# A change to a kernel

A Trainium2 kernel in raw Bass. Each change is traced through the code before it is run; then its result is given, and at the end why.

## The inputs

From the reference program:

~~~python
D_MODEL = 2048
BATCH = 1
SEQ = 128
DEPTH = 1
DEC_BATCH = 1
DEC_SEQ = 256
PAST_LEN = 128
GRID_W = 64
HEAD_DIM = 128
Q_BLOCK = 128
EPS = 1e-6
ROPE_THETA = 10000.0
DA_HEADS = 4
DA_DH = HEAD_DIM // 2
LRU_WIDTH = 512
LRU_BLOCKS = 4
LRU_BS = LRU_WIDTH // LRU_BLOCKS
LRU_C = 8.0
CONV_W = 4
CONV_LEFT = 2
NA_HEADS = 4
NA_ROWS = 8
NA_COLS = 16
GQA_Q_HEADS = 4
GQA_KV_HEADS = 2
IN_SPLITS = (DA_HEADS * HEAD_DIM, DA_HEADS * HEAD_DIM, DA_HEADS * HEAD_DIM,
             LRU_WIDTH, LRU_WIDTH,
             NA_HEADS * HEAD_DIM, NA_HEADS * HEAD_DIM, NA_HEADS * HEAD_DIM,
             GQA_Q_HEADS * HEAD_DIM, GQA_KV_HEADS * HEAD_DIM, GQA_KV_HEADS * HEAD_DIM)
IN_WIDTH = sum(IN_SPLITS)
MIX_WIDTH = DA_HEADS * HEAD_DIM + LRU_WIDTH + NA_HEADS * HEAD_DIM + GQA_Q_HEADS * HEAD_DIM
FFN_HIDDEN = ((8 * D_MODEL // 3 + 255) // 256) * 256
kernel_name = "hybrid_diffusion_parallel_heads_step"
~~~

The reference program's inputs, by name, type and shape:

~~~text
x_prompt: float32 [1, 128, 2048]
x_sample: float32 [1, 256, 2048]
cache_diff_kv: float32 [1, 1, 2, 128, 4, 128]
state_rglru: float32 [1, 1, 2, 512]
cache_na_kv: float32 [1, 1, 2, 128, 4, 128]
cache_gqa_kv: float32 [1, 1, 2, 128, 2, 128]
c: float32 [1, 2048]
c_ctx: float32 [2048]
w_mod: float32 [1, 2048, 12288]
b_mod: float32 [1, 12288]
norm_g: float32 [1, 4, 2048]
w_in: float32 [1, 2048, 5120]
diff_lambda_w: float32 [1, 4, 64]
lru_conv_w: float32 [1, 4, 512]
lru_conv_b: float32 [1, 512]
lru_gate_w: float32 [1, 2, 2, 4, 128, 128]
lru_gate_b: float32 [1, 2, 2, 512]
lru_lambda: float32 [1, 2, 512]
na_rpb: float32 [1, 4, 15, 31]
gqa_qk_g: float32 [1, 2, 128]
w_out: float32 [1, 2048, 2048]
w_ffn_in: float32 [1, 2048, 11264]
w_ffn_out: float32 [1, 5632, 2048]
~~~

## The kernel

This version passes the check below. Parts that the changes do not touch are left out, as marked.

~~~python
from contextlib import ExitStack
import numpy as np
import concourse.bass as bass
from concourse import mybir
F32 = mybir.dt.float32
F32R = mybir.dt.float32r
ALU = mybir.AluOpType
ACT = mybir.ActivationFunctionType
AX_X = mybir.AxisListType.X
P = 128
D = 2048
CTX, LAT = 128, 256
TB = (CTX + LAT) // P
T = CTX + LAT
KD = D // P
NC = 512
KG = 4
HD = 128
IN_W = 5120
IN_N = IN_W // NC
FFN = 5632
FFN_N = FFN // NC
FK = FFN // P
MOD_N = 6 * D // NC
EPS = 1e-6
LAM_INIT = 0.8 - 0.6 * 1.0
GRID_W = 64
BX, DQ, BG, DK, DV, AQ, AK, AV, CQ, CK, CV = 0, 512, 1024, 1536, 1792, 2048, 2560, 3072, 3584, 4096, 4608
IN_BLOCKS = [3, 8, 4, 9, 0, 1, 2, 5, 6, 7]
RAW = 6
RING = 2
HK = KG // 2
KH = KD // 2
KG2 = FK // KG
EARLY = 4
IN_STEPS = IN_N * KG
# ... lines 37 to 43 stand in the diff
    if s < IN_STEPS:
        return ("in",) + in_step(s)
    if s < STEPS:
# ... lines 47 to 65 stand in the diff
N_TILES = len(PLAN)
TILE = {key: t for t, key in enumerate(PLAN)}
GEMM_NO, MOD_NO = {}, {}
# ... lines 69 to 75 stand in the diff
UNITS = [(kind, h, tb) for kind, h in HEADS for tb in range(TB)]
NU = len(UNITS)
A0, C0 = 12, 24
FIRST_GAP = 87
def attention_gaps():
# ... lines 81 to 83 left out
    gaps[base - 2].append((2, "K", 0))
    gaps[base - 1].append((2, "Q", 0))
    for hd, (kind, h) in enumerate(HEADS):
        if kind == "A":
# ... lines 88 to 90 left out
        for tb in range(TB):
            u = TB * hd + tb
            gaps[base + s_at[tb]].append((3, "S", u))
            gaps[base + p_at[tb]].append((1, "P", u))
            gaps[base + v_at[tb]].append((0, "V", u))
        if hd + 1 < len(HEADS):
            if HEADS[hd + 1] not in (("D", 1), ("D", 3)):
                gaps[base + 1].append((2, "K", hd + 1))
# ... lines 99 to 102 left out
    for h in range(4):
        conv[TB * IN_STEPS + h] = ("D", h)
        conv[TB * IN_STEPS + 18 + h] = ("A", h)
# ... lines 106 to 108 left out
for _g in sorted(GAPS):
    for _task in GAPS[_g]:
        if _task[0] in ("P", "K", "Q"):
            T_NO[_task] = len(T_LIST)
            T_LIST.append(_task)
CONV_NO = {_key: _i for _i, (_g, _key) in enumerate(sorted(CONV.items()))}
A_SCALE = {TB * IN_STEPS + 14 + _h: _h for _h in range(4)}
K_SLOT = [0, 0, 1, 1] + [hd % 2 for hd in range(4, 12)]
# ... lines 117 to 119 left out
NA_OFF = 3
NA_RHO = 7
PADW = 48 + 31 + 48
# ... lines 123 to 128 stand in the diff
    RW0 = X0 + TB * D * 4
    HI0 = RW0 + RAW * KG * NC * 4
    H0 = HI0 + RING * KG * NC * 4
    U0 = H0 + 2 * KD * T * 4
    P0 = U0 + FK * T * 4
    def at(name, shape, off, dt=F32):
        return nc.alloc_sbuf_tensor_at(name, shape, dt, offset=base + off)
    x_sb = at("x_sb", [P, TB, D], X0)
    xT = at("xT", [P, KD, T], X0)
# ... lines 138 to 148 left out
    qT = [at(f"qT{s}", [P, T], X0 + 4096 + s * 1536) for s in range(2)]
    pT = at("pT", [P, T], X0 + 7168)
    pb = [at(f"pb{s}", [P, T], X0 + 8704 + s * 1536) for s in range(2)]
    kvA = at("kvA", [P, 2, 512], X0 + 11776)
    kvD = at("kvD", [P, 2, 256], U0 + 55296)
    nabias = at("nabias", [P, 4, 2, 4, GRID_W], U0 + 12288)
    kvC = at("kvC", [P, 2, 512], U0 + 20480)
    rows_st = at("rows_st", [8, P], X0 + 15872)
    raw = at("raw", [P, RAW, KG, NC], RW0)
    whi = at("whi", [P, 2 * RING, HK * NC], HI0, F32R)
    wlo = at("wlo", [P, 2 * RAW, HK * NC], RW0, F32R)
    h_hi = at("h_hi", [P, KD, T], H0, F32R)
    h_lo = at("h_lo", [P, KD, T], H0 + KD * T * 4, F32R)
    j_hi = [at(f"j_hi{s}", [P, KG, T], H0 + s * 12288, F32R) for s in range(2)]
    j_lo = [at(f"j_lo{s}", [P, KG, T], H0 + s * 12288 + 6144, F32R) for s in range(2)]
    y2 = at("y2", [P, TB, D], H0 + KD * T * 4)
    ppad = at("ppad", [GRID_W, 4 * NA_RHO, PADW], H0 + 34816)
    sq = at("sq", [P, KD, T], U0)
    xnT = at("xnT", [P, KD, T], U0 + 12288)
    ysq = at("ysq", [P, 4 * TB, NC], U0 + 12288)
# ... lines 169 to 174 stand in the diff
    rows2 = at("rows2", [P, P], U0 + 57856)
    silu = at("silu", [P, 2, 2, KD], U0 + 58368)
    U = at("U", [P, IN_N, TB, NC], U0)
    pool_t = at("pool_t", [P, 768], U0 + 61440)
    gw = at("gw", [P, 4, P], U0 + 64512)
# ... lines 180 to 185 stand in the diff
    pc2 = at("pc2", [P, P], P0 + 1536)
    modc = at("modc", [P, 96, 2], P0 + 2048)
    stat = at("stat", [P, 2 * KD + 30], P0 + 2816)
    modrow = at("modrow", [P, NC], P0 + 3072)
    diag = at("diag", [P, KG, P], P0 + 3072)
# ... lines 191 to 206 left out
    with ExitStack() as ctx:
        ps = [ctx.enter_context(nc.psum_tensor(f"ps{b}", [P, NC], F32)) for b in range(8)]
        sem = lambda name: ctx.enter_context(nc.semaphore(name))
        raw_in = [sem(f"raw_in{s}") for s in range(RAW)]
        w_hi, w_lo, w_used, m_used = sem("w_hi"), sem("w_lo"), sem("w_used"), sem("m_used")
        par_in, par2_in, x_in, tab_in = sem("par_in"), sem("par2_in"), sem("x_in"), sem("tab_in")
        xp_zero = sem("xp_zero")
        sp_a, sp_e = sem("sp_a"), sem("sp_e")
        par_t, par_cp = sem("par_t"), sem("par_cp")
        silu_t, stat_ok = sem("silu_t"), sem("stat_ok")
        sq_done, rs_done, xn_done = sem("sq_done"), sem("rs_done"), sem("xn_done")
        sq_sum, ms_ps, ms_ok, dg3_ok, rb_ps = sem("sq_sum"), sem("ms_ps"), sem("ms_ok"), sem("dg3_ok"), sem("rb_ps")
        xt_ps = sem("xt_ps")
        h_f, h_hs, h_ls = sem("h_f"), sem("h_hs"), sem("h_ls")
        stat_z, mod_row, mod_tr = sem("stat_z"), sem("mod_row"), sem("mod_tr")
        mod_col, acc_ps, part_a, part_d, u_done, y_done = (sem(n) for n in ("mod_col", "acc_ps", "part_a", "part_d", "u_done", "y_done"))
        l_setup, gw_in = sem("l_setup"), sem("gw_in")
        l_tr, l_xp, l_xc = sem("l_tr"), sem("l_xp"), sem("l_xc")
        l_gate, l_tanh, l_q, l_a, l_tq = sem("l_gate"), sem("l_tanh"), sem("l_q"), sem("l_a"), sem("l_tq")
        l_s, l_mu = sem("l_s"), sem("l_mu")
        l_g1, l_g2, l_gg, l_y = sem("l_g1"), sem("l_g2"), sem("l_gg"), sem("l_y")
        dch, pch = sem("dch"), sem("pch")
        rpb_w, bias_in, bias_ok, nd_sq = sem("rpb_w"), sem("bias_in"), sem("bias_ok"), sem("nd_sq")
        kvd_in, kva_in, kvc_in = sem("kvd_in"), sem("kva_in"), sem("kvc_in")
        lam_p, lam_e, lam_ok = sem("lam_p"), sem("lam_e"), sem("lam_ok")
        rope_ok, mb_hi, mb_lo = sem("rope_ok"), sem("mb_hi"), sem("mb_lo")
        st_t, st_cp = sem("st_t"), sem("st_cp")
        sc_ps, mx, ex, pr = sem("sc_ps"), sem("mx"), sem("ex"), sem("pr")
        t_ps, t_cp, pv_ps, o_ev = sem("t_ps"), sem("t_cp"), sem("pv_ps"), sem("o_ev")
        rc_ok, ss_ok, ra_ok, oa_sc = sem("rc_ok"), sem("ss_ok"), sem("ra_ok"), sem("oa_sc")
        cv_ps, cv_hi, cv_lo = sem("cv_ps"), sem("cv_hi"), sem("cv_lo")
        dg_ok, g_ps, y_part, y_add, y_cp, y_g = (sem(n) for n in ("dg_ok", "g_ps", "y_part", "y_add", "y_cp", "y_g"))
        y_sq, o_ps, x1_ok, x1_in = sem("y_sq"), sem("o_ps"), sem("x1_ok"), sem("x1_in")
        out_st, gate_ok = sem("out_st"), sem("gate_ok")
# ... lines 241 to 246 stand in the diff
            return U[:, col // NC, tb, col % NC:col % NC + w]
        def u3(col, w):
            return U[:, col // NC, :, col % NC:col % NC + w]
# ... lines 250 to 253 left out
        def vblocks(kind, h, tb):
            col = {"A": AV + h * HD, "C": CV + h * HD, "D": DV + h // 2 * HD}[kind]
            if tb == 0:
                return [u1(0, col, HD)]
            hk = h if kind != "D" else h // 2
            cache = {"A": kvA, "C": kvC, "D": kvD}[kind][:, 1, hk * HD:(hk + 1) * HD]
            return [cache, u1(1, col, HD), u1(2, col, HD)]
        def nsoft(kind):
            return 2 if kind == "A" else 1
        KBASE = {"A": 0, "C": 8, "D": 12}
        QCOL = {"A": AQ, "C": CQ, "D": DQ}
# ... lines 265 to 267 left out
        def score_bank(u, j):
            return 4 + j if UNITS[u][0] == "A" else 4 + u % 2
        def probs(u, j):
            return pb[j] if UNITS[u][0] == "A" else pb[u % 2]
        def probs_free(u):
            return T_NO["P", u - 1 if UNITS[u][0] == "A" or u == C0 else u - 2] + 1
        def used(*key):
            return 2 * GEMM_NO[TILE[key]] + 2
# ... lines 276 to 283 left out
        for st in range(STEPS):
            if st < EARLY * KG or st >= IN_STEPS or st % KG == KG - 1:
# ... lines 286 to 289 left out
        def _(sp):
            sp.dma_start(rows1[0:16, :], c.rearrange("a (k p) -> (a k) p", p=P)).then_inc(par_in, 16)
            sp.dma_start(rows1[16:32, :], c_ctx.rearrange("(k p) -> k p", p=P)).then_inc(par_in, 16)
            sp.dma_start(rows1[32:128, :], b_mod.rearrange("a (k p) -> (a k) p", p=P)).then_inc(par_in, 16)
            sp.dma_start(ident[:, :], ident_d).then_inc(par_in, 16)
            for t in range(N_TILES):
# ... lines 296 to 301 stand in the diff
                    i = GATES_AT[PLAN[t]]
                    if i:
                        sp.wait_ge(l_gate, 4 * i)
                    sp.dma_start(gw[:, :, :], gate_w.rearrange("a d g n c e -> (a n) c (d g) e")[i]).then_inc(gw_in, 16)
                sp.dma_start(raw[:, t % RAW].rearrange("p k n -> p (k n)"), wst[t]).then_inc(raw_in[t % RAW], 16)
            for tb in range(TB):
                for b in range(2):
                    part = slice(D // 2 * b, D // 2 * (b + 1))
                    sp.wait_ge(fin, 2 * tb + b + 1)
                    sp.dma_start(y_p[0, :, part] if tb == 0 else y_s[0, (tb - 1) * P:tb * P, part], x_sb[:, tb, part]).then_inc(out_st, 16)
            sp.wait_ge(out_st, 2 * TB * 16)
        @block.scalar
        def _(act):
            def hi(*key):
                t = TILE[key]
                g = GEMM_NO[t]
                act.wait_ge(raw_in[t % RAW], 16 * (t // RAW + 1))
                for b in range(2):
                    if g >= RING:
                        act.wait_ge(w_used, 2 * (g - RING) + b + 1)
                    nc.scalar.activation(whi[:, 2 * (g % RING) + b], raw[:, t % RAW, HK * b:HK * b + HK].rearrange("p k n -> p (k n)"),
# ... lines 323 to 328 left out
            def acc_ready(s, tb):
                if tb < TB - 1:
                    act.wait_ge(acc_ps, 2 * ENDS[s] + tb + 1)
                else:
                    act.wait_ge(w_used, used(*step_key(s)))
# ... lines 334 to 343 left out
            for src in (norm_g.rearrange("a j (k p) -> (a j k) p", p=P),
# ... lines 345 to 349 left out
                act.dma_start(rows2[row:row + src.shape[0], :], src).then_inc(par2_in, 16)
                row += src.shape[0]
            act.wait_ge(par_t, 1)
            nc.scalar.activation(pc1[:, :], ps[4][:, 0:128], ACT.Copy).then_inc(par_cp, 1)
# ... lines 354 to 359 stand in the diff
            nc.scalar.activation(spt[:, 8:16], spt[:, 0:8], ACT.Exp, scale=-1.0).then_inc(sp_e, 1)
            act.wait_ge(x_in, 16)
            for q in range(4):
                nc.scalar.activation(sq[:, KG * q:KG * q + KG, :], xT[:, KG * q:KG * q + KG, :], ACT.Square).then_inc(sq_done, 1)
            def h_high(ks, done, src):
                for k in ks:
                    act.wait_ge(h_f, done + k + 1)
                    nc.scalar.activation(h_hi[:, k, :], src[:, k, :], ACT.Copy).then_inc(h_hs, 1)
# ... lines 368 to 371 left out
            def lru_in(i):
# ... lines 373 to 377 left out
                nc.scalar.activation(XP[:, 2 + L0:2 + L0 + LAT], ps[4][:, CTX:T], ACT.Copy)
                nc.scalar.activation(BGT[:, 0:T], ps[5][:, 0:T], ACT.Copy).then_inc(l_xp, 1)
            def lru_tanh(i):
# ... lines 381 to 383 left out
                nc.scalar.activation(GG[:, 0:T], GT[:, 0:T], ACT.Tanh, scale=0.7978845608028654).then_inc(l_g2, 1)
            def lru_gates(i):
                for g in range(4):
                    d, kind = g % 2, g // 2
                    act.wait_ge(l_gate, i * 4 + g + 1)
                    nc.scalar.activation((RT, II)[kind][d][:, 0:LW], ps[4 + g][:, 0:LW], ACT.Tanh,
                                         bias=hb[:, i + 8 * d + 4 * kind:i + 8 * d + 4 * kind + 1],
                                         scale=0.5).then_inc(l_tanh, 1)
                lru_tanh(i)
                for d in range(2):
                    act.wait_ge(l_q, i * 2 + d + 1)
                    nc.scalar.activation(AA[d][:, 0:LW], RT[d][:, 0:LW], ACT.Exp, scale=-1.0).then_inc(l_a, 1)
                    nc.scalar.activation(TT[d][:, 0:LW], RT[d][:, 0:LW], ACT.Tanh).then_inc(l_tq, 1)
            def lru_sqrt(i):
                for d in range(2):
                    act.wait_ge(l_s, i * 2 + d + 1)
                    nc.scalar.activation(TT[d][:, 0:LW], TT[d][:, 0:LW], ACT.Sqrt, scale=2.0).then_inc(l_mu, 1)
            def norm_squares(heads, col, sl0, done):
                for a in range(TB * heads):
                    if done + a >= 6:
                        act.wait_ge(nd_sq, done + a - 5)
                    nc.scalar.activation(pool_t[:, P * ((done + a) % 6):P * ((done + a) % 6) + P], u1(a // heads, col + a % heads * HD, HD),
                                         ACT.Square, accum_out=nds[:, sl0 + a:sl0 + a + 1]).then_inc(nd_sq, 1)
            def t_out(task):
                kind, what = task
                act.wait_ge(t_ps, T_NO[task] + 1)
                if kind == "P":
# ... lines 411 to 413 left out
                    dst, w = pT[:, 0:w], w
                elif kind == "K":
# ... lines 416 to 419 left out
                    dst, w = kT[K_SLOT[what]][:, :], 4 * P
                else:
                    if what > 1:
                        act.wait_ge(sc_ps, TB * (what - 1))
                    dst, w = qT[what % 2][:, :], T
                nc.scalar.activation(dst, ps[6][:, 0:w], ACT.Copy).then_inc(t_cp, 1)
            def exponent(u):
# ... lines 427 to 432 left out
                for j in range(nsoft(kind)):
                    ins = nc.scalar.activation(probs(u, j)[:, 0:w],
                                               probs(u, j)[:, 0:w] if local else ps[score_bank(u, j)][:, 0:w], ACT.Exp,
                                               bias=negm[:, 2 * (u % 2) + j:2 * (u % 2) + j + 1],
                                               scale=1.0 if local else (0.125 if kind == "A" else HD ** -0.5),
                                               accum_out=psm[:, 2 * (u % 4) + j:2 * (u % 4) + j + 1])
                ins.then_inc(ex, 1)
            def group_out(s, tb):
# ... lines 441 to 455 left out
                elif s >= STEPS - OUT_N:
                    n = s % OUT_N
                    act.wait_ge(y_add, TB * (s - IN_STEPS - OUT_N) + tb + 1)
                    if n == 0 and tb == 0:
                        act.wait_ge(stored, 7 * 16)
                        act.wait_ge(cv_lo, 12)
                    nc.scalar.activation(ysq[:, TB * n + tb, :], y1[n][:, tb, :], ACT.Square,
                                         scale=D ** -0.5, accum_out=yss[:, 4 * tb + n:4 * tb + n + 1]).then_inc(y_sq, 1)
            def gap(s, tb):
# ... lines 465 to 473 left out
                for what, u in GAPS[g]:
                    if what == "V" and UNITS[u][0] == "A":
# ... lines 476 to 479 left out
                        nc.scalar.activation(junk[a % 3][:, :], q_of(u), ACT.Square, accum_out=ssA[:, a:a + 1]).then_inc(ss_ok, 1)
# ... lines 481 to 483 left out
                if g in CONV:
                    kind, h = CONV[g]
                    act.wait_ge(cv_ps, CONV_NO[kind, h] + 1)
                    nc.scalar.activation(h_hi[:, KBASE[kind] + h, :], ps[3][:, 0:T], ACT.Copy).then_inc(cv_hi, 1)
                if s >= STEPS - OUT_N:
                    group_out(s, tb)
            for s in range(STEPS):
                i, phase = (s - EARLY * KG) // 3, (s - EARLY * KG) % 3
                lru = 0 <= i < 4
                m, kgs = mod_tiles(s)
# ... lines 494 to 517 left out
                if s in (IN_STEPS - 2, IN_STEPS - 1):
                    act.wait_ge(w_used, used("in", IN_N - 1, 1))
# ... lines 520 to 525 left out
            def y_out(y, n, last):
                act.wait_ge(w_used, last)
                for tb in range(TB):
                    b = ps[3 * (n % 2) + tb]
                    nc.scalar.activation(y[:, tb, n * NC:(n + 1) * NC], b[:, :], ACT.Copy).then_inc(y_cp, 1)
                    ins = nc.scalar.activation(b[:, :], b[:, :], ACT.Square, scale=D ** -0.5,
                                               accum_out=yss[:, 4 * tb + n:4 * tb + n + 1])
                ins.then_inc(y_done, 1)
            gap(STEPS - 1, 2)
            for tb in range(TB):
                for b in range(2):
                    act.wait_ge(x1_ok, 2 * tb + b + 1)
                    nc.scalar.activation(dump[:, 2 * tb + b, :], x_sb[:, tb, D // 2 * b:D // 2 * (b + 1)], ACT.Square,
                                         scale=D ** -0.5, accum_out=xsh[:, 2 * tb + b:2 * tb + b + 1]).then_inc(sq_done, 1)
            hi("up", 0, 1)
            h_high(range(KD), KD, xnT)
            for f in range(FK):
# ... lines 543 to 548 stand in the diff
            for n in range(4):
                for q in range(KG2):
                    hi("down", n, q)
                    v = n * KG2 + q
# ... lines 553 to 559 stand in the diff
                    if q == 1 and n:
                        y_out(y2, n - 1, used("down", n - 1, KG2 - 1))
            act.wait_ge(w_used, used("down", 3, 1))
            act.wait_ge(g_ps, 16)
            for j in range(2):
                nc.scalar.activation(gate_sb[:, j, :], ps[7 - j][:, :], ACT.Copy).then_inc(gate_ok, 1)
            for tb in range(TB):
                act.wait_ge(o_ps, tb + 1)
                nc.scalar.activation(ysd[:, tb, :], ps[3 + tb][:, :], ACT.Square, scale=D ** -0.5,
                                     accum_out=yss[:, 4 * tb + 3:4 * tb + 4]).then_inc(y_sq, 1)
        @block.tensor
        def _(pe):
            def halves(t):
                g = GEMM_NO[t]
                for b in range(2):
                    pe.wait_ge(w_lo, 2 * g + b + 1)
                    yield b, whi[:, 2 * (g % RING) + b], wlo[:, 2 * (t % RAW) + b]
            def mod_tile(m, kg):
                t = TILE[("mod", m, kg)]
                if kg == 0 and m >= 2:
                    pe.wait_ge(mod_col, m if m >= 8 else m - 1)
                pe.wait_ge(raw_in[t % RAW], 16 * (t // RAW + 1))
# ... lines 582 to 592 left out
            def rows_tile(key, kg, bank, xh, xl, k_last):
                for b, wh, wl in halves(TILE[key]):
# ... lines 595 to 604 left out
                    ins.then_inc(w_used, 1)
# ... lines 606 to 618 left out
            def bank_freed(s, tb):
# ... lines 620 to 632 left out
                elif s <= IN_STEPS + OUT_N:
                    pe.wait_ge(y_part, TB * (s - IN_STEPS - 1) + tb + 1)
                else:
                    pe.wait_ge(y_add, TB * (s - IN_STEPS - OUT_N - 1) + tb + 1)
            def rows_ready(s, k):
                if s < IN_STEPS:
                    pe.wait_ge(h_ls, k + 1)
                elif s < IN_STEPS + OUT_N:
                    pe.wait_ge(mb_lo, k - 3)
                else:
                    pe.wait_ge(cv_lo, {3: 4, 0: 8, 2: 12}[k // KG])
            def step_tile(s, mid, gap):
# ... lines 645 to 647 left out
                first, last = alone or kg == 0, alone or kg == KG - 1
                for tb in range(TB):
# ... lines 650 to 652 left out
                    for b, wh, wl in parts:
# ... lines 654 to 662 left out
                        if tb == TB - 1:
                            ins.then_inc(w_used, 1)
# ... lines 665 to 677 left out
            pe.wait_ge(par_in, 64)
            nc.tensor.transpose(ps[4][:, 0:128], rows1[:, :], ident[:, :]).then_inc(par_t, 1)
            pe.wait_ge(par2_in, 96)
            nc.tensor.transpose(ps[5][:, 0:116], rows2[0:116, :], ident[0:116, 0:116]).then_inc(par_t, 1)
# ... lines 682 to 686 left out
            nc.tensor.matmul(ps[0][:, 0:T], ones[:, :], sq[:, 0, :], start=True, stop=True).then_inc(ms_ps, 1)
# ... lines 688 to 745 left out
            def scores(u):
# ... lines 747 to 753 left out
                for j in range(nsoft(kind)):
                    part = slice(64 * j, 64 * j + 64) if kind == "A" else slice(0, P)
# ... lines 756 to 758 left out
            def p_transposes(u):
# ... lines 760 to 765 left out
                for n in range(width(tb) // P):
                    ins = nc.tensor.transpose(ps[6][:, n * P:(n + 1) * P], probs(u, 0)[:, n * P:(n + 1) * P], ident[:, :])
# ... lines 768 to 776 left out
            def turn_back(kind, h):
                c = CONV_NO[kind, h]
                if c:
                    pe.wait_ge(cv_lo, c)
                if kind == "D":
                    pe.wait_ge(o_ev, TB * (h + 1))
                elif kind == "A":
                    pe.wait_ge(oa_sc, TB * (h + 1))
                else:
# ... lines 786 to 793 stand in the diff
            def gain_bank(idx):
                return (4 + 2 * (idx // 2 % 2) + idx % 2) if idx < 8 else 7 - idx % 2
            def gains(idx):
                pe.wait_ge(dg_ok, idx + 1)
                n = idx // 2
                if idx < 4:
                    pe.wait_ge(ex, NU)
                    pe.wait_ge(o_ev, NU)
                elif idx < 8:
# ... lines 803 to 809 stand in the diff
                    if what == "V":
                        values(n)
                    elif what == "P":
                        p_transposes(n)
                    elif what == "K":
                        keys_turn(n)
                    elif what == "Q":
                        queries_turn(n)
                    else:
# ... lines 819 to 825 stand in the diff
                if g >= TB * (STEPS - OUT_N) and g % TB < 2:
# ... lines 827 to 834 stand in the diff
                i, phase = (s - EARLY * KG + 1) // 3, (s - EARLY * KG + 1) % 3
                if 0 <= i < 4 and phase == 0:
                    lru_turn(i)
# ... lines 838 to 844 left out
            def up(k, bank, w, xs, first, last):
                return nc.tensor.matmul(ps[bank][:, 0:T], w[:, k % KH * P:(k % KH + 1) * P], xs[:, k, :], start=first, stop=last)
            def up_k(k, bank, wh, wl):
                up(k, bank, wh, h_hi, k == 0, False)
                up(k, bank, wh, h_lo, False, False)
                return up(k, bank, wl, h_hi, False, k == KD - 1)
            first = [list(halves(TILE[("up", 0, part)])) for part in range(2)]
            for k in range(KD):
                pe.wait_ge(h_ls, KD + k + 1)
                for part in range(2):
                    b, wh, wl = first[part][k // KH]
                    ins = up_k(k, part, wh, wl)
                    if part == 0 and k % KH == KH - 1:
                        ins.then_inc(w_used, 1)
                if k + 5 < KD:
                    x_transpose(k + 5)
            ins.then_inc(w_used, 2)
            for f in range(1, FK):
                for part in range(2):
                    if f >= 4 and part == 0:
                        pe.wait_ge(h3_ok, f - 3)
                    for b, wh, wl in halves(TILE[("up", f, part)]):
                        for k in range(KH * b, KH * b + KH):
                            ins = up_k(k, 2 * (f % 4) + part, wh, wl)
                        ins.then_inc(w_used, 1)
            for n in range(4):
                if n >= 2:
                    pe.wait_ge(y_done, n - 1)
# ... lines 873 to 880 stand in the diff
                    rows_tile(("down", n, q), q, 3 * (n % 2), j_hi[v % 2], j_lo[v % 2], FK - 1)
                    if q in (4, 8):
                        gains(8 + 2 * n + q // 4 - 1)
        @block.vector
        def _(dve):
            count = [0]
            def link(ins):
                count[0] += 1
                ins.then_inc(dch, 1)
                dve.wait_ge(dch, count[0])
            V = nc.vector
            def lo(*key):
                t = TILE[key]
                g = GEMM_NO[t]
                for b in range(2):
                    dve.wait_ge(w_hi, 2 * g + b + 1)
                    V.tensor_tensor(wlo[:, 2 * (t % RAW) + b], raw[:, t % RAW, HK * b:HK * b + HK].rearrange("p k n -> p (k n)"),
                                    whi[:, 2 * (g % RING) + b].bitcast(F32), ALU.subtract).then_inc(w_lo, 1)
            dve.wait_ge(silu_t, 1)
# ... lines 900 to 905 stand in the diff
            dve.wait_ge(sp_e, 1)
            e8, z8, w8 = spt[:, 8:16], spt[:, 16:24], spt[:, 24:32]
            link(V.tensor_scalar(z8, e8, 2.0, None, ALU.add))
# ... lines 909 to 936 left out
            for q in range(4):
                V.tensor_tensor(xT[:, KG * q:KG * q + KG, :], xT[:, KG * q:KG * q + KG, :],
                                ps[1][:, 0:T].unsqueeze(1).to_broadcast([P, KG, T]), ALU.mult).then_inc(xn_done, 1)
            def mod_out(m):
# ... lines 941 to 944 left out
                V.tensor_tensor(modc[:, k0:k0 + 4, :], modc[:, k0:k0 + 4, :],
                                pc1[:, 32 + k0:36 + k0].unsqueeze(2).to_broadcast([P, 4, 2]), ALU.add).then_inc(mod_col, 1)
            def gain(k0, j, one, ks=range(KD)):
                a, n = ks[0], len(ks)
                g = pc2[:, NG + KD * j + a:NG + KD * j + a + n].unsqueeze(2).to_broadcast([P, n, 2])
                m = modc[:, k0 + a:k0 + a + n, :]
                if one:
                    link(V.scalar_tensor_tensor(m, m, 1.0, g, ALU.add, ALU.mult))
                else:
                    link(V.tensor_tensor(m, m, g, ALU.mult))
            def modulate(k, done, sc, sh):
                if done:
                    dve.wait_ge(xt_ps, k + 1)
                src, dst = (ps[xt_bank(k)], xnT) if done else (xT[:, k], xT)
# ... lines 959 to 962 left out
            def h_low(k, done):
                dve.wait_ge(h_hs, done + k + 1)
                V.tensor_tensor(h_lo[:, k, :], (xnT if done else xT)[:, k, :], h_hi[:, k, :].bitcast(F32), ALU.subtract).then_inc(h_ls, 1)
# ... lines 966 to 971 left out
            def first_h(g):
                dve.wait_ge(mod_col, 2 * g + 2)
# ... lines 974 to 981 left out
            def part_add(s):
                n, kg = in_step(s)
                for tb in range(TB):
                    if tb < TB - 1:
                        dve.wait_ge(acc_ps, 2 * ENDS[s] + tb + 1)
                    else:
                        dve.wait_ge(w_used, used("in", n, kg))
# ... lines 989 to 1003 left out
            def lru_decay(i):
                for d in range(2):
                    dve.wait_ge(l_tanh, i * 4 + d + 1)
                    sp = sp4[:, 4 * d + i:4 * d + i + 1]
                    V.tensor_scalar(RT[d][:, 0:LW], RT[d][:, 0:LW], sp, sp, ALU.mult, ALU.add).then_inc(l_q, 1)
# ... lines 1009 to 1017 left out
            def lru_scan(i):
# ... lines 1019 to 1034 left out
                V.tensor_tensor(U[:, 0, 1:3, i * P:(i + 1) * P], II[0][:, lt].rearrange("p (t f) -> p t f", f=P),
                                GG[:, CTX:T].rearrange("p (t f) -> p t f", f=P), ALU.mult).then_inc(l_y, 1)
            def row_max(u):
# ... lines 1038 to 1040 left out
                scale = 0.125 if kind == "A" else HD ** -0.5
                for j in range(nsoft(kind)):
                    b = ps[score_bank(u, j)]
                    col = 2 * (u % 2) + j
                    src = b[:, 0:w]
                    if kind == "C" and tb > 0:
                        dve.wait_ge(t_ps, probs_free(u))
                        dve.wait_ge(bias_ok, 1)
                        src, scale = probs(u, 0)[:, 0:w], 1.0
# ... lines 1050 to 1074 left out
            def group_add(s, tb):
# ... lines 1076 to 1080 left out
                else:
                    dve.wait_ge(w_used, used(*step_key(s)))
                if j == 1:
                    dve.wait_ge(y_part, TB * n + tb + 1)
                else:
                    dve.wait_ge(y_add, TB * (s - IN_STEPS - 2 * OUT_N) + tb + 1)
                src = y1p if j < 3 else y1
                dst = y1p if j < 2 else y1
                if (j, n, tb) == (2, 3, 0):
                    dve.wait_ge(stored, 7 * 16)
                V.tensor_tensor(dst[n][:, tb, :], src[n][:, tb, :], ps[tb][:, :], ALU.add).then_inc(y_add, 1)
            def gap(s, tb):
# ... lines 1093 to 1108 left out
                        V.tensor_scalar(o, o, rsA[:, a:a + 1], 1.0 - LAM_INIT, ALU.mult, ALU.mult).then_inc(oa_sc, 1)
                if g in CONV:
                    kind, h = CONV[g]
                    dve.wait_ge(cv_hi, CONV_NO[kind, h] + 1)
# ... lines 1113 to 1122 stand in the diff
                for tb in range(TB):
                    dve.wait_ge(y_cp, 3 * n + tb + 1)
                    V.tensor_tensor(y[:, tb, n * NC:(n + 1) * NC], y[:, tb, n * NC:(n + 1) * NC],
                                    ps[7 if tb == 0 else 6][:, :], ALU.mult).then_inc(y_g, 1)
            def y1_gate(n, tb):
                dve.wait_ge(g_ps, 2 * n + (1 if tb == 0 else 2))
                dve.wait_ge(y_sq, TB * n + tb + 1)
                V.tensor_tensor(y1[n][:, tb, :], y1[n][:, tb, :], ps[4 + 2 * (n % 2) + (tb > 0)][:, :], ALU.mult).then_inc(y_g, 1)
            lo("in", *in_step(0))
            for s in range(STEPS):
                i, phase = (s - EARLY * KG) // 3, (s - EARLY * KG) % 3
                lru = 0 <= i < 4
                m, kgs = mod_tiles(s)
# ... lines 1136 to 1141 stand in the diff
                        y1_gate(n - 1, tb)
                if lru and phase == 0:
                    lru_conv(i)
                if KG - 1 in kgs and s < EARLY * KG:
                    mod_out(m)
                if s % 4 == 3 and s < 12:
                    first_h(s // 4 + 1)
                if EARLY <= s < EARLY * KG:
# ... lines 1150 to 1157 stand in the diff
                    lru_decay(i)
                if lru and phase == 2:
                    lru_scan(i)
                if s in (IN_STEPS - 2, IN_STEPS - 1):
                    for b in range(2 * (s % 2), 2 * (s % 2) + 2):
                        dve.wait_ge(mb_hi, b + 1)
                        V.tensor_tensor(h_lo[:, 4 + b, :].rearrange("p (t f) -> p t f", f=P), u3(BX + b * P, P),
# ... lines 1165 to 1174 stand in the diff
                    diagonal(G_M, n + 1, 1, 2 * n + 2)
            dve.wait_ge(x1_in, 32)
            def residual(tb):
# ... lines 1178 to 1185 left out
            def norm_diagonal(tb):
                dve.wait_ge(rs_done, 5 + tb)
                if tb == 0:
                    dve.wait_ge(g_ps, 8)
                V.tensor_scalar(diag[:, tb, :], ident[:, :], xrs[:, tb:tb + 1], None, ALU.mult).then_inc(xn_done, 1)
# ... lines 1191 to 1193 left out
            norm_diagonal(0)
            residual(2)
            norm_diagonal(1)
# ... lines 1197 to 1202 stand in the diff
                dve.wait_ge(s_tanh, f + 1)
# ... lines 1204 to 1219 stand in the diff
                        diagonal(G_F, n, 1 if q == 3 else 0, 8 + 2 * n + (q == 6))
            dve.wait_ge(gate_ok, 2)
            dve.wait_ge(y_g, 21)
            for tb in range(TB):
# ... lines 1224 to 1227 left out
                for b in range(2):
                    c = slice(D // 2 * b, D // 2 * (b + 1))
# ... lines 1230 to 1232 left out
        def _(pool):
            G = nc.gpsimd
            count = [0]
            def link(ins):
                count[0] += 1
                ins.then_inc(pch, 1)
                pool.wait_ge(pch, count[0])
            G.memset(ones[:, :], 1.0)
# ... lines 1241 to 1244 left out
            G.memset(stat[:, 2 * KD:], 0.0).then_inc(stat_z, 1)
            link(G.memset(ppad[:, :, :], 0.0))
            for h in range(4):
                src = bass.AP(tensor=na_rpb.tensor, offset=(h * 15 + 4) * 31, ap=[[0, GRID_W], [31, NA_RHO], [1, 31]])
# ... lines 1249 to 1254 stand in the diff
            G.memset(XP[:, :], 0.0).then_inc(xp_zero, 1)
            pool.dma_start(tables[:, :], tables_d).then_inc(tab_in, 16)
            pool.dma_start(gbc[:, :, :].rearrange("p j d -> p (j d)"),
                           bass.AP(tensor=qk_g.tensor, offset=0, ap=[[0, P], [1, 2 * HD]])).then_inc(tab_in, 16)
            pool.dma_start(lamw[:, :, :].rearrange("p j d -> p (j d)"),
                           bass.AP(tensor=lam_w.tensor, offset=0, ap=[[0, P], [1, 256]])).then_inc(tab_in, 16)
# ... lines 1261 to 1300 left out
            def store(dst, src):
                pool.dma_start(dst, src).then_inc(stored, 16)
                stores[0] += 16
            for n in range(4):
# ... lines 1305 to 1307 left out
                G.tensor_tensor(GT[:, 0:T], GT[:, 0:T], BGT[:, 0:T], ALU.mult).then_inc(l_g1, 1)
                pool.wait_ge(l_g2, n + 1)
                link(G.tensor_scalar(GG[:, 0:T], GG[:, 0:T], 1.0, 0.5, ALU.add, ALU.mult))
                G.tensor_tensor(GG[:, 0:T], GG[:, 0:T], BGT[:, 0:T], ALU.mult).then_inc(l_gg, 1)
# ... lines 1312 to 1338 left out
            for h in range(4):
                for r in range(4):
                    src = bass.AP(tensor=rpb_pad.tensor, offset=(h * NA_RHO + NA_OFF - r) * PADW + GRID_W - 1,
                                  ap=[[4 * NA_RHO * PADW - 1, GRID_W], [PADW, 4], [1, GRID_W]])
                    pool.dma_start(nabias[r % 2 * GRID_W:(r % 2 + 1) * GRID_W, h, r // 2], src).then_inc(bias_in, 16)
            pool.wait_ge(bias_in, 256)
            nb = nabias[:, :, :, :, :].rearrange("p h q i w -> p (h q i) w")
            G.tensor_tensor(nb, nb, tables[:, 0:64].unsqueeze(1).to_broadcast([P, 32, GRID_W]), ALU.add).then_inc(bias_ok, 1)
# ... lines 1347 to 1373 left out
            for tb in range(TB):
                r = xrs[:, tb:tb + 1]
                pool.wait_ge(sq_done, 4 + 2 * tb + 1)
                link(G.tensor_scalar(r, xsh[:, 2 * tb:2 * tb + 1], 1.0, EPS, ALU.mult, ALU.add))
                pool.wait_ge(sq_done, 4 + 2 * tb + 2)
                link(G.tensor_tensor(r, r, xsh[:, 2 * tb + 1:2 * tb + 2], ALU.add))
                G.tensor_tensor(r, r, negh[:, 0:1], ALU.pow).then_inc(rs_done, 1)
            pool.wait_ge(rs_done, 7)
            row_means(y_done, 3)
            for tb in range(TB):
                pool.wait_ge(y_sq, 12 + tb + 1)
                row_scale(tb)
            pool.wait_ge(stored, stores[0])
# ... lines 1387 to 1389 left out
_OUTS = [(1, CTX, D), (1, LAT, D), (1, 1, 2, CTX, 4, HD), (1, 1, 2, 512), (1, 1, 2, CTX, 4, HD), (1, 1, 2, CTX, 2, HD)]
def weight_tiles(w_mod, w_in, w_out, w_ffn_in, w_ffn_out):
# ... lines 1392 to 1394 left out
    def chunk(w, n):
        return w[:, P * n:P * (n + 1)].reshape(KD, P, P).transpose(1, 0, 2).reshape(P, KD * P)
    out = np.empty((N_TILES, P, KG * NC), w_mod.dtype)
# ... lines 1398 to 1403 stand in the diff
            out[t] = rows(w_out, a, b)
        elif kind == "up":
            out[t] = chunk(w_ffn_in, FK + a if b == 0 else a)
# ... lines 1407 to 1409 left out
def shape_tables():
# ... lines 1411 to 1416 left out
    for half in (16, 32):
# ... lines 1418 to 1420 left out
        for f in (np.cos, np.sin):
            v = f(ang.astype(np.float32)).astype(np.float32).reshape(2, P, m)
            parts.append(v.transpose(1, 0, 2).reshape(P, 2 * m))
# ... lines 1424 to 1441 left out
~~~

## The check

Each version is built for the chip and then run in the instruction-level simulator with its race detector on. The run must end, and the outputs must be finite and agree with the reference within bounds. A version can fail by a data race, a semaphore race, a deadlock, NaN or inf, wrong values, a read of memory that it has not written, or a refusal by the build. The simulator fills memory that was never written with NaN and refuses most reads of bytes that still belong to an earlier tile. The race detector takes semaphore waits and drains, with what follows from them, as order. Queue order serves between TensorE's matmuls and transposes, except in the row-tile case below; on another engine it does not order a compute instruction's write after an earlier compute instruction's read, whatever the distance. It also counts as data races, when nothing orders them, two engines on one PSUM bank and 32-partition quadrant, reads included; two matmuls from different row tiles of one tiling mode into one bank and quadrant; and two Pool instructions in which different Q7 cores both read or both write the same 16 partitions, the cores being counted from each operand's start partition. A wait on an engine's compute instruction covers its earlier compute instructions. Most reads of SBUF or PSUM bytes last written under another tensor's name are refused, padding included.

## Change 1, to the kernel above

~~~diff
--- before.py
+++ after.py
@@ -37,7 +37,8 @@
 OUT_N = D // NC
 OUT_KG = [1, 3, 0, 2]
 STEPS = IN_STEPS + OUT_N * KG
-MOD_ORDER = [4, 0, 5, 1, 6, 2, 7, 3] + list(range(8, 24))
+MOD_ORDER = [4, 0, 5, 1, 6, 2, 7, 3] + list(range(8, 20))
+GATE_F = 4
 def in_step(s):
     return (s % EARLY, s // EARLY) if s < EARLY * KG else (s // KG, s % KG)
 def step_key(s):
@@ -47,19 +48,19 @@
         return ("out", s % OUT_N, OUT_KG[(s - IN_STEPS) // OUT_N])
     return ("up", 0, 0)
 def mod_tiles(s):
-    if s < IN_STEPS:
-        m, first = 2 + s // 2, s % 2 * 2
-        return m, [] if s == 0 else [0, 1, 2, 3] if s == 1 else [first, first + 1]
-    if s - IN_STEPS in (2, 3, 4, 5):
-        m, first = 22 + (s - IN_STEPS - 2) // 2, s % 2 * 2
-        return m, [first, first + 1]
-    return 0, []
+    m, first = 2 + s // 2, s % 2 * 2
+    if s == 0 or m >= len(MOD_ORDER):
+        return 0, []
+    return m, [0, 1, 2, 3] if s == 1 else [first, first + 1]
 def tile_plan():
     plan = [("mod", m, kg) for m in range(2) for kg in range(KG)]
     for s in range(STEPS):
         m, kgs = mod_tiles(s)
         plan += [("mod", m, kg) for kg in kgs] + [step_key(s)]
-    plan += [("up", f, part) for f in range(FK) for part in range(2)]
+    for f in range(FK):
+        plan += [("up", f, part) for part in range(2)]
+        if GATE_F <= f < GATE_F + KD:
+            plan.append(("gate", f - GATE_F, 0))
     plan += [("down", n, q) for n in range(D // NC) for q in range(KG2)]
     return plan
 PLAN = tile_plan()
@@ -69,7 +70,7 @@
 for _t, _key in enumerate(PLAN):
     if _key[0] == "mod":
         MOD_NO[_t] = len(MOD_NO)
-    else:
+    elif _key[0] != "gate":
         GEMM_NO[_t] = len(GEMM_NO)
 SH_M, SC_M, G_M, SH_F, SC_F, G_F = (KD * j for j in range(6))
 HEADS = [("D", h) for h in range(4)] + [("A", h) for h in range(4)] + [("C", h) for h in range(4)]
@@ -123,6 +124,7 @@
 def build(nc, wst, xt_d, x_p, x_s, cdiff, state, cna, cgqa, c, c_ctx, b_mod, norm_g, lam_w, conv_w,
           conv_b, gate_w, gate_b, lru_lam, na_rpb, qk_g, ident_d, tables_d,
           y_p, y_s, o_diff, o_state, o_na, o_gqa):
+    silu_d = nc.dram_tensor("silu_rows", (2 * KD, P), F32, kind="Internal").ap()
     rpb_pad = nc.dram_tensor("rpb_pad", (GRID_W, 4 * NA_RHO * PADW), F32, kind="Internal").ap()
     base = (nc.sbuf_base + 31) // 32 * 32
     X0 = 0
@@ -169,6 +171,7 @@
     dump = at("dump", [P, 2 * TB, D // 2], H0)
     ysd = at("ysd", [P, TB, NC], U0)
     gate_sb = at("gate_sb", [P, 2, NC], U0 + 8192)
+    diag_b = at("diag_b", [P, KG, P], U0 + 43008)
     dg3 = at("dg3", [P, TB, P], U0 + 2 * TB * D * 4)
     dsel = at("dsel", [P, TB, P], U0 + 2 * TB * D * 4 + 1536)
     rows1 = at("rows1", [P, P], U0 + 57344)
@@ -180,6 +183,9 @@
     y1 = [at(f"y1_{n}", [P, TB, NC], off) for n, off in enumerate((U0, U0 + 61440, U0 + 6144, U0 + 36864))]
     y1p = y1[0:3] + [at("y1p_3", [P, TB, NC], X0 + 16384)]
     h3T = at("h3T", [P, FK, T], U0)
+    srow = at("srow", [2 * KD, P], U0 + 58880)
+    sbc = at("sbc", [P, 2, D], U0 + 51200)
+    product = at("product", [P, D], U0 + 43008)
     ident = at("ident", [P, P], P0)
     ones = at("ones", [P, P], P0 + 512)
     pc1 = at("pc1", [P, P], P0 + 1024)
@@ -241,6 +247,7 @@
         s_tanh, s_silu, h3_ok = sem("s_tanh"), sem("s_silu"), sem("h3_ok")
         jh, jl = sem("jh"), sem("jl")
         fin = sem("fin")
+        srow_t, srow_ok, srow_w, sbc_in, dot_ok = (sem(n) for n in ("srow_t", "srow_ok", "srow_w", "sbc_in", "dot_ok"))
         stored = sem("stored")
         block = ctx.enter_context(nc.Block())
         def u1(tb, col, w):
@@ -296,6 +303,8 @@
                 if t >= RAW:
                     if t - RAW in GEMM_NO:
                         sp.wait_ge(w_used, 2 * GEMM_NO[t - RAW] + 2)
+                    elif PLAN[t - RAW][0] == "gate":
+                        sp.wait_ge(dot_ok, 2 * PLAN[t - RAW][1] + 2)
                     else:
                         sp.wait_ge(m_used, MOD_NO[t - RAW] + 1)
                 if PLAN[t] in GATES_AT:
@@ -354,6 +363,8 @@
             act.wait_ge(par_cp, 1)
             nc.scalar.activation(silu[:, 0].rearrange("p j k -> p (j k)"), pc1[:, 0:32], ACT.Tanh,
                                  scale=0.5).then_inc(silu_t, 1)
+            act.wait_ge(par_in, 64)
+            nc.scalar.activation(srow[:, :], rows1[0:2 * KD, :], ACT.Tanh, scale=0.5).then_inc(srow_t, 1)
             act.wait_ge(par_t, 2)
             nc.scalar.activation(pc2[:, 0:116], ps[5][:, 0:116], ACT.Copy).then_inc(par_cp, 1)
             act.wait_ge(sp_a, 1)
@@ -543,6 +554,8 @@
                 if f + 1 < FK:
                     hi("up", f + 1, 0)
                 act.wait_ge(w_used, used("up", f, 0))
+                if f == 28:
+                    act.wait_ge(dot_ok, 2 * KD)
                 nc.scalar.activation(h3T[:, f, :], ps[2 * (f % 4)][:, 0:T], ACT.Tanh, scale=0.5).then_inc(s_tanh, 1)
                 if f + 1 < FK:
                     hi("up", f + 1, 1)
@@ -553,7 +566,7 @@
                     if n == 0:
                         act.wait_ge(h3_ok, KG * q + KG)
                     if v < 2:
-                        act.wait_ge(w_used, used("up", FK - 1, 1))
+                        act.wait_ge(w_used, used("up", FK - 1, 1) - 1 + v)
                     else:
                         act.wait_ge(w_used, used("down", (v - 2) // KG2, (v - 2) % KG2))
                     nc.scalar.activation(j_hi[v % 2][:, :, :], h3T[:, KG * q:KG * q + KG, :], ACT.Copy).then_inc(jh, 1)
@@ -786,8 +799,6 @@
                     pe.wait_ge(o_ev, C0 + TB * (h + 1))
                 if (kind, h) == ("D", 0):
                     pe.wait_ge(st_cp, 1)
-                if (kind, h) == ("A", 0):
-                    pe.wait_ge(mod_col, 24)
                 for tb in range(TB):
                     ins = nc.tensor.transpose(ps[3][:, tb * P:(tb + 1) * P], u1(tb, QCOL[kind] + h * HD, HD), ident[:, :])
                 ins.then_inc(cv_ps, 1)
@@ -803,7 +814,8 @@
                     pe.wait_ge(y_g, 3 * (n - 1))
                 else:
                     pe.wait_ge(y_g, 3 * n)
-                nc.tensor.matmul(ps[gain_bank(idx)][:, :], ones[:, :], diag[:, :, :].rearrange("p f n -> p (f n)"),
+                src = diag_b if idx < 8 and idx % 2 else diag
+                nc.tensor.matmul(ps[gain_bank(idx)][:, :], ones[:, :], src[:, :, :].rearrange("p f n -> p (f n)"),
                                  start=True, stop=True).then_inc(g_ps, 1)
             def gap(g):
                 for what, n in GAPS[g]:
@@ -819,7 +831,7 @@
                         scores(n)
                 if g == TB * IN_STEPS - 1:
                     pe.wait_ge(l_y, 4)
-                    pe.wait_ge(mod_col, 22)
+                    pe.wait_ge(mod_col, 20)
                     nc.tensor.transpose(ps[3][0:8, 0:P], stc[:, :], ident[:, :]).then_inc(st_t, 1)
                 if g in CONV:
                     turn_back(*CONV[g])
@@ -827,8 +839,6 @@
                     gains(2 * (g // TB - STEPS + OUT_N) + g % TB)
             for s in range(STEPS):
                 m, kgs = mod_tiles(s)
-                if m >= 22 and kgs and kgs[0] == 0:
-                    pe.wait_ge(cv_lo, 4)
                 for kg in kgs:
                     mod_tile(m, kg)
                 step_tile(s, m if KG - 1 in kgs else None, gap)
@@ -873,8 +883,8 @@
                 for q in range(KG2):
                     v = n * KG2 + q
                     pe.wait_ge(jl, v + 1)
-                    if v == 0:
-                        pe.wait_ge(h3_ok, FK)
+                    if v < 2:
+                        pe.wait_ge(h3_ok, FK - 2 + 2 * v)
                     if v == 4 * KG2 - 1:
                         last_tile(("down", n, q), q, 3 * (n % 2), j_hi[v % 2], j_lo[v % 2], FK - 1)
                         break
@@ -900,6 +910,9 @@
             link(V.scalar_tensor_tensor(silu[:, 1].rearrange("p j k -> p (j k)"), silu[:, 0].rearrange("p j k -> p (j k)"),
                                         1.0, pc1[:, 0:32], ALU.add, ALU.mult))
             V.tensor_scalar(stat[:, 0:2 * KD].rearrange("p (k j) -> p j k", j=2), silu[:, 1], 0.5, None, ALU.mult).then_inc(stat_ok, 1)
+            dve.wait_ge(srow_t, 1)
+            link(V.scalar_tensor_tensor(srow[:, :], srow[:, :], 1.0, rows1[0:2 * KD, :], ALU.add, ALU.mult))
+            V.tensor_scalar(srow[:, :], srow[:, :], 0.5, None, ALU.mult).then_inc(srow_ok, 1)
             dve.wait_ge(par_cp, 2)
             V.tensor_scalar(hb[:, :], pc2[:, GB:GB + 16], 0.5, None, ALU.mult).then_inc(l_setup, 1)
             V.scalar_tensor_tensor(spt[:, 0:8], pc2[:, LL:LL + 8], -1.0, pc2[:, LL:LL + 8], ALU.mult, ALU.max).then_inc(sp_a, 1)
@@ -1113,10 +1126,13 @@
                     k = KBASE[kind] + h
                     V.tensor_tensor(h_lo[:, k, :], ps[3][:, 0:T], h_hi[:, k, :].bitcast(F32), ALU.subtract).then_inc(cv_lo, 1)
             def diagonal(g0, n, cond, idx):
-                if idx:
+                if idx >= 8:
                     dve.wait_ge(g_ps, idx)
+                elif idx >= 2:
+                    dve.wait_ge(g_ps, idx - 1)
+                dst = diag_b if idx < 8 and idx % 2 else diag
                 for f in range(4):
-                    ins = V.tensor_scalar(diag[:, f, :], ident[:, :], modc[:, g0 + 4 * n + f, cond:cond + 1], None, ALU.mult)
+                    ins = V.tensor_scalar(dst[:, f, :], ident[:, :], modc[:, g0 + 4 * n + f, cond:cond + 1], None, ALU.mult)
                 ins.then_inc(dg_ok, 1)
             def y_gate(y, n, idx):
                 dve.wait_ge(g_ps, idx + 2)
@@ -1136,6 +1152,8 @@
                 n = s - (STEPS - OUT_N)
                 if s > EARLY * KG:
                     gap(s - 1, 2)
+                if n >= 0:
+                    diagonal(G_M, n, 0, 2 * n + 1)
                 lo(*step_key(s + 1))
                 if n > 0:
                     for tb in range(TB):
@@ -1150,8 +1168,6 @@
                     part_add(s)
                 if s >= EARLY * KG:
                     gap(s, 0)
-                    if n >= 0:
-                        diagonal(G_M, n, 0, 2 * n + 1)
                     if KG - 1 in kgs:
                         mod_out(m)
                 if lru and phase == 1:
@@ -1165,10 +1181,9 @@
                                         h_hi[:, 4 + b, :].rearrange("p (t f) -> p t f", f=P).bitcast(F32),
                                         ALU.subtract).then_inc(mb_lo, 1)
                 if s == IN_STEPS + 7:
-                    dve.wait_ge(mod_col, 24)
+                    dve.wait_ge(mod_col, 20)
                     gain(G_M, 1, False)
                     gain(SC_F, 2, True)
-                    gain(G_F, 3, False)
                 if s >= EARLY * KG:
                     gap(s, 1)
                 if -1 <= n < OUT_N - 1:
@@ -1197,6 +1212,22 @@
             norm_diagonal(2)
             lo("up", 0, 1)
             mod_and_split(range(KD), KD, SC_F, SH_F)
+            def j_low(v):
+                q = v % KG2
+                dve.wait_ge(jh, v + 1)
+                V.tensor_tensor(j_lo[v % 2][:, :, :], h3T[:, KG * q:KG * q + KG, :], j_hi[v % 2][:, :, :].bitcast(F32),
+                                ALU.subtract).then_inc(jl, 1)
+            def gate_dots(j):
+                t = TILE[("gate", j, 0)]
+                w = raw[:, t % RAW].rearrange("p k n -> p (k n)")
+                if j == 0:
+                    dve.wait_ge(sbc_in, 16)
+                else:
+                    dve.wait_ge(dot_ok, 2 * j)
+                dve.wait_ge(raw_in[t % RAW], 16 * (t // RAW + 1))
+                for c, dst in ((0, product[:, :]), (1, w)):
+                    V.scalar_tensor_tensor(dst, w, 1.0, sbc[:, c, :], ALU.mult, ALU.mult,
+                                           accum_out=modc[:, G_F + j, c:c + 1]).then_inc(dot_ok, 1)
             for f in range(FK):
                 if f + 1 < FK:
                     lo("up", f + 1, 0)
@@ -1204,16 +1235,25 @@
                 V.scalar_tensor_tensor(h3T[:, f, :], h3T[:, f, :], 1.0, ps[2 * (f % 4)][:, 0:T], ALU.add, ALU.mult).then_inc(s_silu, 1)
                 if f + 1 < FK:
                     lo("up", f + 1, 1)
+                if f == FK - 1:
+                    lo("down", 0, 0)
+                    j_low(0)
                 dve.wait_ge(w_used, used("up", f, 1))
                 dve.wait_ge(s_silu, f + 1)
                 V.scalar_tensor_tensor(h3T[:, f, :], h3T[:, f, :], 0.5, ps[2 * (f % 4) + 1][:, 0:T], ALU.mult, ALU.mult).then_inc(h3_ok, 1)
+                if GATE_F <= f < GATE_F + KD:
+                    gate_dots(f - GATE_F)
+                if f == GATE_F + KD:
+                    dve.wait_ge(dot_ok, 2 * KD)
+                    link(V.tensor_tensor(modc[:, G_F:G_F + KD, :], modc[:, G_F:G_F + KD, :],
+                                         pc1[:, 32 + G_F:32 + G_F + KD].unsqueeze(2).to_broadcast([P, KD, 2]), ALU.add))
+                    gain(G_F, 3, False)
             for n in range(4):
                 for q in range(KG2):
                     v = n * KG2 + q
-                    lo("down", n, q)
-                    dve.wait_ge(jh, v + 1)
-                    V.tensor_tensor(j_lo[v % 2][:, :, :], h3T[:, KG * q:KG * q + KG, :], j_hi[v % 2][:, :, :].bitcast(F32),
-                                    ALU.subtract).then_inc(jl, 1)
+                    if v:
+                        lo("down", n, q)
+                        j_low(v)
                     if q == 1 and n:
                         y_gate(y2, n - 1, 8 + 2 * (n - 1))
                     if q in (3, 6):
@@ -1249,6 +1289,8 @@
                 pool.dma_start(ppad[:, NA_RHO * h:NA_RHO * (h + 1), 48:79], src).then_inc(rpb_w, 16)
             pool.wait_ge(rpb_w, 64)
             pool.dma_start(rpb_pad, ppad[:, :, :].rearrange("p r w -> p (r w)")).then_inc(rpb_w, 16)
+            pool.wait_ge(srow_ok, 1)
+            pool.dma_start(silu_d, srow[:, :]).then_inc(srow_w, 16)
             pool.wait_ge(ms_ok, 1)
             inv_rms(xrs[:, :], xss[:, :], 3, D).then_inc(rs_done, 1)
             pool.wait_ge(h_ls, KD)
@@ -1398,6 +1440,8 @@
     for t, (kind, a, b) in enumerate(PLAN):
         if kind == "mod":
             out[t] = rows(w_mod, MOD_ORDER[a], b)
+        elif kind == "gate":
+            out[t] = w_mod[:, P * (G_F + a):P * (G_F + a + 1)].T
         elif kind == "in":
             out[t] = rows(w_in, IN_BLOCKS[a], b)
         elif kind == "out":
~~~

### Trace

1. Hunks in order.
- MOD_ORDER shrinks from 24 to 20 entries and `GATE_F = 4` is added. `mod_tiles` returns nothing from m = 20. The plan gains 16 `("gate", j, 0)` tiles after up f = 4..19. Gate tiles get no GEMM_NO.
- `silu_d` is a new internal DRAM tensor (32 x 128).
- New SBUF names: `diag_b` (U0+43008, 2048 B), `srow` (U0+58880, 512 B), `sbc` (U0+51200, 16384 B), `product` (U0+43008, 8192 B).
- New semaphores: srow_t, srow_ok, srow_w, sbc_in, dot_ok.
- SP: reuse of a raw slot after a gate tile waits on dot_ok.
- ACT: Tanh of rows1 into srow; a dot_ok wait at f = 28; an earlier `w_used` wait for v = 0.
- PE: mod_col 24 and cv_lo waits go, 22 becomes 20, gains take diag or diag_b, and h3_ok waits are 42 and 44.
- DVE: srow becomes silu; diagonal is moved and double-buffered; G_F gain is moved; j_low and gate_dots are new.
- Pool: `silu_d` is stored from srow. Host: the gate tile is a transposed w_mod chunk.

2. Mod schedule. m = 2 + s // 2, so s = 1 gives m = 2 with four kgs, s = 2 gives m = 3 with kgs 0 and 1, s = 35 gives m = 19 with kgs 2 and 3, and s = 36 gives m = 20 and nothing. Tiles m = 0..19 all exist. MOD_ORDER ends at 19, and G_F starts at k = 80, which is block 20. Blocks 20 to 23 are thus the gate tiles, and `mod_col` ends at 20, as `dve.wait_ge(mod_col, 20)` expects. The counts agree.

3. Raw slots with gate tiles. Does SP know when a gate slot is free? `sp.wait_ge(dot_ok, 2 * PLAN[t - RAW][1] + 2)`: j = 0 needs 2, j = 15 needs 32. gate_dots(j) increments twice, the second time after writing `w` in place. The later tile is loaded only then. `raw_in[t % RAW]` uses t // RAW + 1, which counts every tile. Gate tiles are in no GEMM_NO, so whi slots g % RING stay even.

4. Layout. FK*T*4 = 67584 B from U0. sbc runs 51200..67584 and product 43008..51200, which is h3T f = 28 upward (28 * 1536 = 43008). The last gate dots are at f = 19; ACT waits `dot_ok, 2 * KD` = 32 before writing f = 28. That closes overwriting of either buffer by h3T.

5. Gate dots, operands. scalar_tensor_tensor takes two SBUF tensors, [P, 2048] each, from partition 0, both f32, with accum_out [P,1] in modc. Legal. Tile row p holds w_mod[:, P*(G_F+j)+p], and sbc must hold silu rows broadcast over partitions, c = 0 and c = 1. Who writes sbc?

6. Following sbc. The printed lines that name it are the `at(...)` line and the read `sbc[:, c, :]`. The semaphore `sbc_in` is created in this diff, so the left-out, unchanged lines cannot increment it. The hunk headers confirm that no line is added on balance in between: the Pool hunk is `-1249,6 +1289,8`, leaving an offset of 42, and the next is `-1398,6 +1440,8`, again 42. Among ACT hunks, 354 to 363 then 543 to 554 agree after two added lines; SP's 296 to 303 adds two and reaches the ACT offset 9. The only DMA added is `pool.dma_start(silu_d, srow[:, :]).then_inc(srow_w, 16)`. Nothing reads `silu_d`, and nothing waits on srow_w.

7. Consequence. At f = 4 DVE runs gate_dots(0), with `dve.wait_ge(sbc_in, 16)`. The value stays 0. DVE stops after h3_ok reaches 5. PE at f = 9 waits `h3_ok` 6 and stops; DVE never issues lo for ("up", 6, 0). ACT follows and SP stops on slots. No path leads out, so this hang occurs on every schedule. The never-written sbc would be read only past the wait, so it is not reached.

8. Is something met earlier? srow first: rows1 is ready after par_in 64, ACT writes srow and increments srow_t, DVE waits srow_t and links the first op, then the second gives srow_ok, which Pool awaits before its DMA. srow at 58880..59392 lies past silu's end at 58624 and rows2's end at 58368. Each access is ordered so far.

9. srow lies inside U block 9, tb = 1 (57344..59392). That block is filled at about s = 39. The DMA's read of srow has srow_w as its completion, and no one waits on it. The Trainium skill says DMA completion is not ordered by issue, so a wait on a later Pool DMA (tab_in, say) is not an order by hardware rules. How the detector counts a wait on a later DMA of the same Pool queue is not shown. This stays a possible race, long before up f = 4.

10. diag_b occupies 43008..45056, U block 7 tb 0, the C queries. It is first written at s = 52, after gap(51, 2). Step 52 is kg = 2 and needs cv_lo 12, all C heads turned back. Whether those conversions precede it rests on conv lines left out; the final group's need of 12 suggests they do. diagonal idx = 1 has no wait, idx = 2 waits g_ps 1, idx = 3 waits 2, idx = 7 waits 6: each waits for the gain two earlier in its own buffer. idx 8 waits 8 and reuses diag after all.

11. Down start. v = 0 overwrites h_hi k = 0..7 (H0..12288); `used("up", 43, 1) - 1` means half 0 is done. v = 1 covers k = 8..15 and waits for both. PE waits h3_ok 42 before banks 0..2: up 40 used banks 0 and 1, up 41 banks 2 and 3, so 42 is exact. v = 1 waits 44. j_low(0) waits jh 1, whose ACT side needs only h3_ok 4 and PE's half 0. No cycle there.

12. Weighing. The missing broadcast load leaves `dve.wait_ge(sbc_in, 16)` with no increment; that is certain. The unwaited read of srow against U block 9 is possible as an earlier race, depending on how queue completion is counted. The forecast is a deadlock at up f = 4, with the race second.

Verdict before the run: it deadlocks (chance of passing: 2 in 100).

### Result

The version deadlocked.

~~~text
DeadlockException: Deadlock detected!
simulate(): machine quiescent with 43 timeline(s) still parked — deadlock:
  core 0 I-14200: parked on SemWait { wait: SyncWait { sync_type: semaphore, id: 211, ant_name: Some("sbc_in"), wait_mode: sem_ge_imm, wait_value: Some(16), wait_reg: None }, receive_overhead_ns: 11 }
  core 0 I-15401: parked on SemWait { wait: SyncWait { sync_type: semaphore, id: 141, ant_name: Some("y_done"), wait_mode: sem_ge_imm, wait_value: Some(3), wait_reg: None }, receive_overhead_ns: 35 }
  core 0 I-1848: parked on SemWait { wait: SyncWait { sync_type: semaphore, id: 103, ant_name: Some("raw_in3"), wait_mode: sem_ge_imm, wait_value: Some(416), wait_reg: None }, receive_overhead_ns: 4 }
  core 0 I-439: parked on SemWait { wait: SyncWait { sync_type: semaphore, id: 212, ant_name: Some("dot_ok"), wait_mode: sem_ge_imm, wait_value: Some(2), wait_reg: None }, receive_overhead_ns: 0 }
  core 0 I-6989: parked on SemWait { wait: SyncWait { sync_type: semaphore, id: 107, ant_name: Some("w_lo"), wait_mode: sem_ge_imm, wait_value: Some(137), wait_reg: None }, receive_overhead_ns: 29 }
[cut]
~~~

## Trying a fix

Steps 6 and 7 found it: I-14200 is parked on `sbc_in` at 16, which nothing increments, and I-439 on `dot_ok` at 2. A repair must load `sbc` from `silu_d` after the last `y1` read. Step 9's unwaited `srow` read gets an `srow_w` wait.

~~~diff
--- before.py
+++ after.py
@@ -1292,4 +1292,5 @@
             pool.wait_ge(srow_ok, 1)
             pool.dma_start(silu_d, srow[:, :]).then_inc(srow_w, 16)
+            pool.wait_ge(srow_w, 16)
             pool.wait_ge(ms_ok, 1)
             inv_rms(xrs[:, :], xss[:, :], 3, D).then_inc(rs_done, 1)
@@ -1421,4 +1422,7 @@
                 link(G.tensor_tensor(r, r, xsh[:, 2 * tb + 1:2 * tb + 2], ALU.add))
                 G.tensor_tensor(r, r, negh[:, 0:1], ALU.pow).then_inc(rs_done, 1)
+            pool.wait_ge(stored, stores[0])
+            pool.dma_start(sbc[:, :, :].rearrange("p j d -> p (j d)"),
+                           bass.AP(tensor=silu_d.tensor, offset=0, ap=[[0, P], [1, 2 * D]])).then_inc(sbc_in, 16)
             pool.wait_ge(rs_done, 7)
             row_means(y_done, 3)
~~~

One load brings `sbc_in` to 16, with 4096 contiguous values per partition in the order of `sbc[:, c, :]`. Pool has by then waited for `sq_done` 10, hence for `x1_ok` 6, and for every store, so `y1[1]` and the U blocks are likely free. The early `srow_w` wait orders later work through `rs_done`. The left-out residual lines and layouts, and the gate arithmetic not yet run, remain the risk. Chance of passing: 80 in 100.

The patched version passed the check.

The run confirms that the load raises `sbc_in` to 16 and that the outputs agree; the patched version was not run on a chip. The patch cures the hang. It adds two waits: Pool waits for `srow_w` before `inv_rms`, and the load waits for every store. The `srow_w` wait also orders the load's read of `silu_d` after the first DMA's write of it, which queue order does not. No run tested these two waits alone. That `srow`, `y1[1]` and the U blocks are safe partly rested on guesses at left-out lines.

## Why change 1 failed

The deciding rule comes from the code, confirmed by the message: a wait on a count that nothing raises never ends. Before the change, G_F came through mod tiles and `dve.wait_ge(mod_col, 24)`, whose increments `mod_out` supplied, so no staged copy was needed. A chip would hang too; the Trainium skill's page on debugging hangs lists unsatisfiable semaphore waits as a cause (not run).

The trace in hindsight. The forecast was right, and by the true cause; step 6 decided it by finding no writer of `sbc` and no increment of `sbc_in`.

Step 7 is false at "PE at f = 9 waits `h3_ok` 6 and stops": TensorE stops at up f = 6, on `w_lo` 137, before it reaches f = 9.

Step 9 is false where it says that a wait on a later Pool DMA is not an order here. Within one ring a later packet's write comes after an earlier packet's read, and all 16 engines post the increments of a Pool DMA, so a wait for the later DMA's full count covers the earlier DMA's reads.

Step 9's possible race of the `srow` store against U block 9 rested on left-out Pool lines. The patched version waits on `srow_w` right after the store, so its pass does not show whether the store was safe without that wait. Step 10 rested on left-out conversion lines. The passing run raised no objection to step 10's `diag_b` or step 11's early down start.

To carry over. When a change adds a staging path through DRAM with new semaphores, match each new `wait_ge` with its increment and each new buffer's read with its write. Hunk offsets can show that no line was added or removed on balance between two hunks.
